# Final-norm tail: a second broadcast of the reciprocal root in PSUM for ScalarE, with its own semaphore

A Trainium2 kernel in raw Bass, reviewed for correctness before it was run.

## The reference

~~~python
import jax, jax.numpy as jnp
from jax import lax
import numpy as np
D_MODEL = 1024
BATCH = 1
SEQ = 512
DEPTH = 2
DEC_BATCH = 8
DEC_SEQ = 16
PAST_LEN = 256
CHUNK = 64
N_HEADS = 8
HEAD_DIM = 64
ATT_W = N_HEADS * HEAD_DIM
IDX_HEADS = 4
IDX_DIM = 64
TOPK_MAX = 256
CONV_W = 512
CONV_K = 3
D_FF = 2816
Q_BLOCK = 64
ROPE_THETA = 10000.0
EPS = 1e-6
NEG = -1e30
IDX_SCALE = (IDX_DIM ** -0.5) * (IDX_HEADS ** -0.5)
IN_SIZES = (ATT_W, ATT_W, ATT_W, IDX_HEADS * IDX_DIM, IDX_DIM, IDX_HEADS, CONV_W, CONV_W, CONV_W, 2 * D_MODEL)
W_IN_COLS = sum(IN_SIZES)
kernel_name = 'dsa_shortconv_macaron_stream_step'
def rms_norm(x, g):
    xf = x.astype(jnp.float32)
    y = xf * lax.rsqrt(jnp.mean(xf * xf, axis=-1, keepdims=True) + EPS)
    return (y * g.astype(jnp.float32)).astype(x.dtype)
def half_swiglu(x, g, w_up, w_down):
    h = rms_norm(x, g)
    a, b = jnp.split(h @ w_up, 2, axis=-1)
    return x + 0.5 * ((jax.nn.silu(a) * b) @ w_down)
def rope(x, pos):
    half = x.shape[-1] // 2
    freqs = ROPE_THETA ** (-jnp.arange(half, dtype=jnp.float32) / half)
    ang = pos.astype(jnp.float32)[:, None] * freqs[None, :]
    cos = jnp.cos(ang)[:, None, :]
    sin = jnp.sin(ang)[:, None, :]
    xf = x.astype(jnp.float32)
    x1, x2 = xf[..., :half], xf[..., half:]
    return jnp.concatenate([x1 * cos - x2 * sin, x1 * sin + x2 * cos], axis=-1).astype(x.dtype)
def dsa_attend(q, qi, wi, k_all, v_all, ki_all, q_pos, k_pos, top_k):
    B = q.shape[0]
    s_idx = jnp.einsum('bthd,bsd->bths', qi, ki_all).astype(jnp.float32)
    score = jnp.einsum('bths,bth->bts', jax.nn.relu(s_idx), wi.astype(jnp.float32)) * IDX_SCALE
    q_chunk = q_pos // CHUNK
    k_chunk = k_pos // CHUNK
    adm = k_chunk[None, :] <= q_chunk[:, None]
    score = jnp.where(adm[None], score, NEG)
    _, idx = lax.top_k(score, top_k)
    valid = k_chunk[idx] <= q_chunk[None, :, None]
    bidx = jnp.arange(B)[:, None, None]
    k_sel = k_all[bidx, idx]
    v_sel = v_all[bidx, idx]
    logits = jnp.einsum('bthd,btkhd->bhtk', q, k_sel).astype(jnp.float32) * (HEAD_DIM ** -0.5)
    logits = jnp.where(valid[:, None], logits, NEG)
    p = jax.nn.softmax(logits, axis=-1).astype(v_sel.dtype)
    return jnp.einsum('bhtk,btkhd->bthd', p, v_sel)
def sparse_attention(q, qi, wi, k_all, v_all, ki_all, q_pos, k_pos, top_k):
    B, T = q.shape[0], q.shape[1]
    if T <= Q_BLOCK:
        return dsa_attend(q, qi, wi, k_all, v_all, ki_all, q_pos, k_pos, top_k)
    nb = T // Q_BLOCK
    def blk(a):
        return jnp.moveaxis(a.reshape((B, nb, Q_BLOCK) + a.shape[2:]), 1, 0)
    xs = (blk(q), blk(qi), blk(wi), q_pos.reshape(nb, Q_BLOCK))
    out = lax.map(lambda s: dsa_attend(s[0], s[1], s[2], k_all, v_all, ki_all, s[3], k_pos, top_k), xs)
    return jnp.moveaxis(out, 0, 1).reshape(B, T, N_HEADS, HEAD_DIM)
def split_cols(p):
    offs = []
    acc = 0
    for s in IN_SIZES[:-1]:
        acc += s
        offs.append(acc)
    return jnp.split(p, offs, axis=-1)
def layer(x, pos, k_past, v_past, ki_past, conv_past,
          ffn1_norm, ffn1_up, ffn1_down, mix_norm, w_in, conv_w, w_branch, w_out,
          ffn2_norm, ffn2_up, ffn2_down):
    B, T, _ = x.shape
    x = half_swiglu(x, ffn1_norm, ffn1_up, ffn1_down)
    h = rms_norm(x, mix_norm)
    q, k, v, qi, ki, wi, cb, cc, cx, gates = split_cols(h @ w_in)
    q = rope(q.reshape(B, T, N_HEADS, HEAD_DIM), pos)
    k = rope(k.reshape(B, T, N_HEADS, HEAD_DIM), pos)
    v = v.reshape(B, T, N_HEADS, HEAD_DIM)
    qi = rope(qi.reshape(B, T, IDX_HEADS, IDX_DIM), pos)
    ki = rope(ki[:, :, None, :], pos)[:, :, 0, :]
    u = cc * cx
    if k_past is None:
        k_all, v_all, ki_all = k, v, ki
        k_pos = pos
        conv_prev = jnp.zeros((B, CONV_K - 1, CONV_W), u.dtype)
    else:
        k_all = jnp.concatenate([k_past, k], axis=1)
        v_all = jnp.concatenate([v_past, v], axis=1)
        ki_all = jnp.concatenate([ki_past, ki], axis=1)
        k_pos = jnp.arange(k_all.shape[1])
        conv_prev = conv_past
    top_k = min(TOPK_MAX, k_all.shape[1] // 4)
    o_att = sparse_attention(q, qi, wi, k_all, v_all, ki_all, pos, k_pos, top_k).reshape(B, T, ATT_W)
    u_pad = jnp.concatenate([conv_prev, u], axis=1)
    y_conv = conv_w[0] * u_pad[:, 0:T]
    for j in range(1, CONV_K):
        y_conv = y_conv + conv_w[j] * u_pad[:, j:j + T]
    o_conv = cb * y_conv
    y_a = o_att @ w_branch[:ATT_W]
    y_b = o_conv @ w_branch[ATT_W:]
    g_a, g_b = jnp.split(jax.nn.sigmoid(gates), 2, axis=-1)
    x = x + (g_a * y_a + g_b * y_b) @ w_out
    x = half_swiglu(x, ffn2_norm, ffn2_up, ffn2_down)
    return x, k, v, ki, u_pad[:, -(CONV_K - 1):]
def setup_inputs(seed: int = 0) -> dict:
    key = jax.random.key(seed)
    ks = jax.random.split(key, 20)
    f = jnp.float32
    def w(k, shape, fan_in):
        return jax.random.normal(k, shape, f) * (fan_in ** -0.5)
    def gain(k, shape):
        return 1.0 + 0.01 * jax.random.normal(k, shape, f)
    return {
        'x_prompt': jax.random.normal(ks[0], (BATCH, SEQ, D_MODEL), f),
        'x_sample': jax.random.normal(ks[1], (DEC_BATCH, DEC_SEQ, D_MODEL), f),
        'cache_k': jax.random.normal(ks[2], (DEPTH, DEC_BATCH, PAST_LEN, N_HEADS, HEAD_DIM), f),
        'cache_v': jax.random.normal(ks[3], (DEPTH, DEC_BATCH, PAST_LEN, N_HEADS, HEAD_DIM), f),
        'cache_kidx': jax.random.normal(ks[4], (DEPTH, DEC_BATCH, PAST_LEN, IDX_DIM), f),
        'state_conv': jax.random.normal(ks[5], (DEPTH, DEC_BATCH, CONV_K - 1, CONV_W), f),
        'ffn1_norm': gain(ks[6], (DEPTH, D_MODEL)),
        'ffn1_up': w(ks[7], (DEPTH, D_MODEL, 2 * D_FF), D_MODEL),
        'ffn1_down': w(ks[8], (DEPTH, D_FF, D_MODEL), D_FF),
        'mix_norm': gain(ks[9], (DEPTH, D_MODEL)),
        'w_in': w(ks[10], (DEPTH, D_MODEL, W_IN_COLS), D_MODEL),
        'conv_w': w(ks[11], (DEPTH, CONV_K, CONV_W), CONV_K),
        'w_branch': w(ks[12], (DEPTH, ATT_W + CONV_W, D_MODEL), ATT_W),
        'w_out': w(ks[13], (DEPTH, D_MODEL, D_MODEL), D_MODEL),
        'ffn2_norm': gain(ks[14], (DEPTH, D_MODEL)),
        'ffn2_up': w(ks[15], (DEPTH, D_MODEL, 2 * D_FF), D_MODEL),
        'ffn2_down': w(ks[16], (DEPTH, D_FF, D_MODEL), D_FF),
        'final_norm': gain(ks[17], (D_MODEL,)),
    }
def reference(x_prompt, x_sample, cache_k, cache_v, cache_kidx, state_conv,
              ffn1_norm, ffn1_up, ffn1_down, mix_norm, w_in, conv_w, w_branch, w_out,
              ffn2_norm, ffn2_up, ffn2_down, final_norm):
    pos_p = jnp.arange(x_prompt.shape[1])
    pos_s = cache_k.shape[2] + jnp.arange(x_sample.shape[1])
    xp, xs = x_prompt, x_sample
    kp, vp, kip, cp = [], [], [], []
    kss, vss, kis, cs = [], [], [], []
    for i in range(DEPTH):
        wts = (ffn1_norm[i], ffn1_up[i], ffn1_down[i], mix_norm[i], w_in[i], conv_w[i],
               w_branch[i], w_out[i], ffn2_norm[i], ffn2_up[i], ffn2_down[i])
        xp, k1, v1, ki1, c1 = layer(xp, pos_p, None, None, None, None, *wts)
        xs, k2, v2, ki2, c2 = layer(xs, pos_s, cache_k[i], cache_v[i], cache_kidx[i], state_conv[i], *wts)
        kp.append(k1); vp.append(v1); kip.append(ki1); cp.append(c1)
        kss.append(k2); vss.append(v2); kis.append(ki2); cs.append(c2)
    y_prompt = rms_norm(xp, final_norm)
    y_sample = rms_norm(xs, final_norm)
    return (y_prompt, y_sample,
            jnp.stack(kp), jnp.stack(vp), jnp.stack(kip), jnp.stack(cp),
            jnp.stack(kss), jnp.stack(vss), jnp.stack(kis), jnp.stack(cs))
_drawn_inputs = setup_inputs
def setup_inputs(seed=0):
    import zlib
    import numpy as np
    out = dict(_drawn_inputs(seed))
    spreads = {}
    factors = {'ffn1_norm': 4.025,
     'ffn2_norm': 51.784,
     'final_norm': 188.797,
     'mix_norm': 3.648,
     'cache_k': 3.185,
     'cache_v': 4.357}
    for name, (base, spread) in spreads.items():
        noise = np.random.default_rng([zlib.crc32(name.encode()), seed]).standard_normal(out[name].shape)
        drawn = base * np.exp(spread * noise) if base else spread * noise
        out[name] = __import__('jax').numpy.asarray(drawn.astype(out[name].dtype))
    for name, factor in factors.items():
        out[name] = (out[name] * factor).astype(out[name].dtype)
    return out
~~~

## The kernel before

This version failed with a data race:

~~~text
PsumBankConflict: PSUM bank conflict (core 0): Activation READ(bank) and the earlier DVE READ(bank) both use PSUM bank 4, partitions 0-31, and nothing orders them: the earlier instruction is DVE instruction #2689 and engine Activation is only synchronized with DVE instructions through #2683. Two engines may not access one 2048-byte PSUM bank within the same 32-partition quadrant at the same time, reads included and whether or not their bytes overlap (here partitions 0-127 on DVE and 0-127 on Activation): the bank is one single-ported RAM per partition and the hardware does not arbitrate. On trn2 the NEFF runs to completion and NRT reports TRAINIUM_NC_ERROR_TYPE_PSUM_COLLISION (NRT_EXEC_COMPLETED_WITH_ERR, code 1004), a colliding read can return corrupted data and a colliding Activation or DVE write is mostly dropped; measured for every pairing of a PE write, an Activation read or write and a DVE read or write in one block, clean across quadrants and across banks. Order the two with a semaphore wait, or put them on different banks. (neuron-cc's scheduler fences such pairs, in a pass concourse does not run; Tile serializes the accesses to each PSUM bank.)
[cut]
~~~

Parts that the change does not touch are left out, as marked.

~~~python
from contextlib import ExitStack
import numpy as np
import concourse.bass as bass
from concourse import mybir
D_MODEL, SEQ, DEPTH, STREAMS, NEW, PAST = 1024, 512, 2, 8, 16, 256
HEADS, HD, ATT_W = 8, 64, 512
IDX_HEADS, CONV_W, D_FF = 4, 512, 2816
EPS = 1e-6
TOP_PROMPT = min(256, SEQ // 4)
TOP_STREAM = min(256, (PAST + NEW) // 4)
P = 128
T = SEQ + STREAMS * NEW
KEYS = PAST + NEW
HALF = T // 2
KB = D_MODEL // P
TT = T // P
FB = D_FF // P
GROUPS = [8, 7, 7]
AB = ATT_W // P
CB = CONV_W // P
PLAIN = 3
SEGMENTS = [GROUPS[0] - PLAIN] + GROUPS[1:]
NP = sum(SEGMENTS)
assert all(n % 2 for n in SEGMENTS)
FIRST_PAIR = [sum(SEGMENTS[:g]) for g in range(len(SEGMENTS))]
LAST_PAIR = [FIRST_PAIR[g] + SEGMENTS[g] - 1 for g in range(len(SEGMENTS))]
FFN_WEIGHTS = 2 * FB + KB * len(GROUPS)
FFN_TILES = 2 * PLAIN + KB * len(GROUPS)
Q_AT, V_AT = 3, 3 + 2 * AB + 1
PROJ = V_AT + KB // 2 + 3 * CB
PROJ_RES = 3 + 2 * AB + 1 + 3 * CB
MIX_TILES = PROJ + 3 * KB + KB
FFN1_AT, MIX_AT, FFN2_AT = 0, FFN_TILES, FFN_TILES + MIX_TILES
GATE_AT = MIX_AT + PROJ
OUT_AT = GATE_AT + 3 * KB
WEIGHTS = 2 * FFN_WEIGHTS + MIX_TILES
TILES = 2 * FFN_TILES + MIX_TILES
MIX_RES, GATE_RES = FFN_TILES, FFN_TILES + PROJ_RES
OUT_RES, FFN2_RES = GATE_RES + 2 * KB, GATE_RES + 3 * KB
RESULTS = FFN2_RES + FFN_TILES
ALL_TILES = DEPTH * WEIGHTS
NEG = -1e30
TAKEN = -3.0e38
MASK = -float(2 ** 100)
IDX_UNITS = [(t, h) for t in (3, 2, 1) for h in range(IDX_HEADS)] + [(4, h) for h in range(IDX_HEADS)]
IDX_COLS = {1: 2 * P, 2: 3 * P, 3: 4 * P, 4: PAST + P}
SLOTS = IDX_COLS[4] + (-TOP_STREAM) % 8
ROUNDS = {1: TOP_PROMPT // 8, 2: TOP_PROMPT // 8, 3: TOP_PROMPT // 8, 4: (TOP_STREAM + 7) // 8}
NROUNDS = max(ROUNDS.values())
ATT_UNITS, ITEMS = [], []
# ... lines 51 to 56 left out
NU, NI, PAIRS = len(ATT_UNITS), len(ITEMS), HEADS // 2
ITEM_OF = [i for i, units in enumerate(ITEMS) for _ in units]
PROMPT_BEFORE = [sum(k == "prompt" for k, _, _ in ATT_UNITS[:u]) for u in range(NU)]
CONV_AT, CONV_RES = GATE_AT - 3 * CB, GATE_RES - 3 * CB
assert GATE_AT % 2 == FFN_TILES % 2 == PLAIN * 2 % 2 == TILES % 2 == RESULTS % 2 == MIX_AT % 2 == MIX_RES % 2 == CONV_AT % 2 == CONV_RES % 2 == 0
EARLY_CONV = 6
UNITS_AFTER = [0, 0, 1, 1, 1, 1, 2, 2]
SPREAD_AFTER = 1
SUM_BEFORE = 5
PART = T // 4
BEFORE_V = 5
LATE_CONV = 3 * CB - EARLY_CONV
ACT_SQUARES = 5
WARM_UP = 5
POOLED = 2
PIECES = [[] for _ in range(NU + 3)]
# ... lines 73 to 75 left out
LATE_DONE = {_s: _t for _s in range(NU + 3) for _t, _c in PIECES[_s] if _c == KB - 1}
F = mybir.dt.float32
R = mybir.dt.float32r
B16 = mybir.dt.bfloat16
ALU = mybir.AluOpType
ACT = mybir.ActivationFunctionType
AX = mybir.AxisListType.X
def build(nc, wts, x_in, gains_in, cos_in, sin_in, ident_in, bmask_in, convw_in, state_in,
          kcache_in, vcache_in, kidx_in, y_out, k_out, v_out, ki_out, conv_out):
    ctx = ExitStack()
    with ctx:
        spot = [(nc.sbuf_base + 31) // 32 * 32]
# ... lines 88 to 115 left out
        kiT = at("kiT", [P, T], F, mix_at + 10 * part)
        v_sb = at("v_sb", [P, TT, ATT_W], F, mix_at + 11 * part)
        q_lo = at("q_lo", [P, AB, T], R, mix_at)
        k_lo = at("k_lo", [P, AB, T], R, mix_at + 4 * part)
        v_lo = at("v_lo", [P, TT, ATT_W], R, mix_at + 11 * part)
        v_hi = [at(f"v_hi{i}", [P, 4, P], R, mix_at + 8 * part + 2048 * i) for i in range(2)]
        masks = at("masks", [P, 10 * P], B16, mix_at + 15 * part)
# ... lines 123 to 172 left out
        bmask, _ = new("bmask", [P, P], B16)
        ident, _ = new("ident", [P, P])
        ident_b, _ = new("ident_b", [P, P], B16)
        spread, _ = new("spread", [P, 2, HEADS, NEW], B16)
# ... lines 177 to 181 left out
        tails, _ = new("tails", [P, CB, 2 + 2 * STREAMS])
        top8, _ = new("top8", [P, 4, 8])
        wi, _ = new("wi", [P, TT, IDX_HEADS])
        pick, _ = new("pick", [P, 1])
        r_tok, _ = new("r_tok", [P, TT])
        neg_max, _ = new("neg_max", [P, 4])
        total, _ = new("total", [P, 4])
        inv, _ = new("inv", [P, 4])
        zero = total[:, 3:4]
        waited, _ = new("waited", [P, 6])
        warm = waited[:, 4:5]
        lin = [ctx.enter_context(nc.psum_tensor(f"lin{i}", [P, 2, 512], F)) for i in range(2)]
        bank = ctx.enter_context(nc.psum_tensor("bank", [P, 4, 512], F))
        logit_banks = [bank[:, 0, :], bank[:, 1, :]]
        turn_banks = [bank[:, 2, :], lin[1][:, 1, :]]
        value_banks = [lin[1][:, 0, :]] + [bank[:, i, :] for i in range(4)]
        out_banks = [bank[:, 3, :], lin[1][:, 0, :]]
        left = [bank[:, 0, 0:HALF], bank[:, 3, 0:HALF]]
        middle = [bank[:, 1, 0:HALF], lin[0][:, 0, 0:HALF]]
        right = [bank[:, 2, 0:HALF], lin[0][:, 1, 0:HALF]]
        def halves(ap):
            return ap.rearrange("p (a n) -> p a n", a=2)
        def quarters(ap):
            return ap.rearrange("p (a n) -> p a n", a=4)
        mean, root_, step_part, root_inv = [tmp[:, 2, i * PART:(i + 1) * PART] for i in range(4)]
        spread_out = bank[:, 0:4, 0:PART]
        small = [top8[:, i, 0:TT] for i in range(4)]
        last_spread = bank[:, 0:2, :].rearrange("p a n -> p (a n)")[:, 0:T]
        def res(slot):
            return lin[slot][:, :, 0:HALF]
        class Signal:
            def __init__(self, name, per_layer, ahead=0):
                self.sem = ctx.enter_context(nc.semaphore(name))
                self.per_layer, self.ahead = per_layer, ahead
            def count(self, L, k):
                return L * self.per_layer + (k + self.ahead)
        raw_in = [ctx.enter_context(nc.semaphore(f"raw_in{i}")) for i in range(2)]
        consts_in = ctx.enter_context(nc.semaphore("consts_in"))
        gains_landed = ctx.enter_context(nc.semaphore("gains_landed"))
        x_landed = [ctx.enter_context(nc.semaphore(f"x_landed{j}")) for j in range(KB)]
        hi_ready = Signal("hi_ready", TILES)
        lo_ready = Signal("lo_ready", TILES)
        tile_done = Signal("tile_done", TILES)
        evacuated = Signal("evacuated", RESULTS, 2)
        silu_done = Signal("silu_done", 2 * FB)
        silu_scaled = Signal("silu_scaled", 2 * (PLAIN - 1))
        pair_in = [Signal("pair_in_even", 32 * 2 * sum((n + 1) // 2 for n in SEGMENTS)),
                   Signal("pair_in_odd", 32 * 2 * sum(n // 2 for n in SEGMENTS))]
        sums_done = {k: Signal(f"sum_{k}", 2 * NP) for k in ("S1", "S2", "S3", "S4")}
        strip_hi_done = {k: Signal(f"hi_done_{k}", 2 * NP) for k in strip_hi}
        strip_ready = {k: Signal(f"ready_{k}", 2 * NP) for k in strip_hi}
        product_done = {k: Signal(f"done_{k}", 2 * NP) for k in ("M1", "M2", "M3", "M4", "M5", "M6", "M7")}
        u1_kept = Signal("u1_kept", 2 * NP)
        u2_kept = Signal("u2_kept", 2 * NP)
        u3_kept = Signal("u3_kept", 2 * NP)
# ... lines 237 to 248 left out
        first_squares = ctx.enter_context(nc.semaphore("first_squares"))
        more_squares = ctx.enter_context(nc.semaphore("more_squares"))
        gain_in_place = ctx.enter_context(nc.semaphore("gain_in_place"))
# ... lines 252 to 259 left out
        mean_done = Signal("mean_done", 3, 1)
        spread_done = Signal("spread_done", 3, 1)
        r_ready = Signal("r_ready", 3, 1)
        tables_in = Signal("tables_in", 32)
# ... lines 264 to 296 left out
        logits_done = Signal("logits_done", NU)
        max_done = Signal("max_done", NU)
        exp_done = Signal("exp_done", NU)
        inv_done = Signal("inv_done", NU)
        strip_done = Signal("strip_done", STREAMS)
        prob_done = Signal("prob_done", 4 * HEADS)
        turned = Signal("turned", NU)
        kq_hi = Signal("kq_hi", PAIRS)
        kq_split = Signal("kq_split", PAIRS)
        v_hi_done = Signal("v_hi_done", PAIRS)
        v_split = Signal("v_split", PAIRS)
        pT_hi = Signal("pT_hi", NU)
        pT_split = Signal("pT_split", 4 * HEADS)
        pv_done = Signal("pv_done", NI)
        o_rows_out = Signal("o_rows_out", STREAMS)
        o_rows_turned = Signal("o_rows_turned", STREAMS)
        o_kept = Signal("o_kept", NI)
        o_att_hi = Signal("o_att_hi", AB)
        o_att_lo = Signal("o_att_lo", AB)
        gate_done = Signal("gate_done", 2 * KB)
        mixed = Signal("mixed", 3 * KB, 1)
        m_hi_done = Signal("m_hi_done", KB)
        m_ready = Signal("m_ready", KB)
        v_scaled = Signal("v_scaled", 1)
        stored = Signal("stored", 16 * 3)
        tails_stored = Signal("tails_stored", 16)
        x_weighed = ctx.enter_context(nc.semaphore("x_weighed"))
        r_copied = ctx.enter_context(nc.semaphore("r_copied"))
        y_pooled = ctx.enter_context(nc.semaphore("y_pooled"))
        y_scaled = ctx.enter_context(nc.semaphore("y_scaled"))
        y_stored = ctx.enter_context(nc.semaphore("y_stored"))
        ident_in_place = ctx.enter_context(nc.semaphore("ident_in_place"))
        ones_set = ctx.enter_context(nc.semaphore("ones_set"))
        def hidden_of(q):
            f, k = divmod(q, NP)
            return f * FB + PLAIN + k
        def pairs_landed(L, q):
            f, k = divmod(q, NP)
            g = max(g for g in range(len(SEGMENTS)) if FIRST_PAIR[g] <= k)
            i = k - FIRST_PAIR[g]
            side = i % 2
            per_ffn = sum((n + 1 - side) // 2 for n in SEGMENTS)
            before = sum((n + 1 - side) // 2 for n in SEGMENTS[:g])
            return pair_in[side].sem, pair_in[side].count(L, 32 * (f * per_ffn + before + i // 2 + 1))
        block = ctx.enter_context(nc.Block())
        NCONST = 2
        @block.sync
        def _(sp):
            for j in range(KB):
                if j in (0, 2):
                    s = j // 2
                    sp.dma_start(w_raw[:, s, :], wts[s]).then_inc(raw_in[s], 16)
                sp.dma_start(x[:, j, :], x_in[:, j, :]).then_inc(x_landed[j], 16)
            for dst, src in ((ident[:, :], ident_in), (bmask_f[:, :], bmask_in)):
                sp.dma_start(dst, src).then_inc(consts_in, 16)
            def load(L, n, weight, after_odd=None):
# ... lines 353 to 409 left out
        def _(pool):
# ... lines 411 to 420 left out
            def normalise(L, u):
                n = unit_columns(u)
                pool.wait_ge(inv_done.sem, inv_done.count(L, u + 1))
                p_ = probs[u % 3][:, 0:n]
                nc.gpsimd.tensor_tensor(p_, p_, inv[:, u % 3:u % 3 + 1].to_broadcast([P, n]),
                                        ALU.mult).then_inc(prob_done.sem, 1)
            def weigh_past(L, ct):
                st, sc, first = state[:, ct, :, :], past[:, ct, :, :], past[:, CB, :, 0:1]
                w = [convw[:, ct, i:i + 1].unsqueeze(2).to_broadcast([P, STREAMS, 2 - i]) for i in range(2)]
                if ct == 0:
                    pool.wait_ge(layer_in.sem, layer_in.count(L, 48))
# ... lines 432 to 478 left out
            for L in range(DEPTH):
# ... lines 480 to 521 left out
                ffn(L, 1, FFN2_AT)
            pool.wait_ge(r_copied, 1)
            pool.wait_ge(x_weighed, POOLED)
            for j in range(POOLED):
                nc.gpsimd.tensor_tensor(x[:, j, :], x[:, j, :], r[:, :], ALU.mult).then_inc(y_pooled, 1)
        @block.tensor
        def _(pe):
            def passes(out, s, c, rhs_hi, rhs_lo, first, last):
                whi, wlo = w_hi[:, s, c * P:(c + 1) * P], w_lo[:, s, c * P:(c + 1) * P]
                for n, (w, a) in enumerate(((whi, rhs_hi), (whi, rhs_lo), (wlo, rhs_hi))):
                    for half in range(2):
                        ins = nc.tensor.matmul(out[:, half, :], w, a[:, half * HALF:(half + 1) * HALF],
                                               start=first and n == 0, stop=last and n == 2)
                return ins
# ... lines 536 to 558 left out
            def value_tile(L, j):
                n = MIX_AT + V_AT + j
                pe.wait_ge(lo_ready.sem, lo_ready.count(L, n + 1))
                for c in range(2):
                    w = [z[:, n % 2, c * ATT_W:(c + 1) * ATT_W] for z in (w_hi, w_lo)]
                    for t in range(TT):
                        tok = [z[:, 2 * j + c, t * P:(t + 1) * P] for z in (h_hi, h_lo)]
                        for i, (a, b) in enumerate(((0, 0), (0, 1), (1, 0))):
                            ins = nc.tensor.matmul(value_banks[t], tok[a], w[b], start=j == c == i == 0,
                                                   stop=2 * j + c == KB - 1 and i == 2)
                ins.then_inc(tile_done.sem, 1)
            def sum_squares(L, p):
                pe.wait_ge(acc_done.sem, acc_done.count(L, p * KB))
                for g in range(4):
                    ins = nc.tensor.matmul(bank[32 * g:32 * g + 32, 2, 0:PART], ones[:, 0:1].to_broadcast([P, 32]),
                                           acc[:, g * PART:(g + 1) * PART], start=True, stop=True)
                ins.then_inc(sum_done.sem, 1)
            def sum_last_squares():
                for i, part_ in enumerate((acc, sq)):
                    if i == 0:
                        pe.wait_ge(acc_done.sem, acc_done.count(DEPTH - 1, 3 * KB - 1))
                    else:
                        pe.wait_ge(sq_done.sem, sq_done.count(DEPTH - 1, 3 * KB))
                    for t in range(TT):
                        ins = nc.tensor.matmul(bank[:, 2, t:t + 1], part_[:, t * P:(t + 1) * P], ones[:, 0:1],
                                               start=i == 0, stop=True, skip_group_check=True)
                ins.then_inc(sum_done.sem, 1)
            def spread_last():
                pe.wait_ge(newton.sem, newton.count(DEPTH, 0))
                for t in range(TT):
                    ins = nc.tensor.matmul(last_spread[:, t * P:(t + 1) * P], small[3][:, t:t + 1].to_broadcast([P, P]),
                                           ident[:, :], start=True, stop=True)
                ins.then_inc(spread_done.sem, 1)
            def sum_first_squares(j):
                if j < ACT_SQUARES:
                    pe.wait_ge(first_squares, j + 1)
                else:
                    pe.wait_ge(more_squares, j + 1 - ACT_SQUARES)
                for g in range(4):
                    ins = nc.tensor.matmul(bank[32 * g:32 * g + 32, 2, 0:PART], ones[:, 0:1].to_broadcast([P, 32]),
                                           squares[:, j, g * PART:(g + 1) * PART], start=j == 0, stop=j == KB - 1)
                if j == KB - 1:
                    ins.then_inc(sum_done.sem, 1)
            def opening_pair():
                def half_products(s, w, a, c, first=False, last=False):
                    for half in range(2):
                        ins = nc.tensor.matmul(lin[s][:, half, 0:HALF], w[:, s, c * P:(c + 1) * P],
                                               a[:, c, half * HALF:(half + 1) * HALF], start=first, stop=last)
                    return ins
                for c in range(KB):
                    pe.wait_ge(h_hi_done.sem, h_hi_done.count(0, c + 1 - KB))
                    for s in range(2):
                        if c == 0:
                            pe.wait_ge(hi_ready.sem, hi_ready.count(0, s + 1))
                        half_products(s, w_hi, h_hi, c, first=c == 0)
                    pe.wait_ge(h_ready.sem, h_ready.count(0, c + 1 - KB))
                    for s in range(2):
                        half_products(s, w_hi, h_lo, c)
                    if c >= 4:
                        sum_first_squares(c - 4)
# ... lines 619 to 627 left out
            def spread_r(L, p):
                pe.wait_ge(newton.sem, newton.count(L, 5 * p))
                for g in range(4):
                    rows = slice(32 * g, 32 * g + 32)
                    ins = nc.tensor.matmul(bank[:, g, 0:PART], pick[rows, 0:1].to_broadcast([32, P]),
                                           root_inv[rows, :], start=True, stop=True)
                ins.then_inc(spread_done.sem, 1)
            def second_linear(L, n, m, p):
                blocks = iter(range(KB))
# ... lines 637 to 640 left out
            def product(L, q, i, name):
# ... lines 642 to 651 left out
                for c in range(4):
                    for n, (a, b) in enumerate(((0, 0), (0, 1), (1, 0))):
                        ins = nc.tensor.matmul(out, w[a][:, c * P:(c + 1) * P], tokens[b][:, c, :],
                                               start=opens and c == n == 0, stop=c == 3 and n == 2,
                                               skip_group_check=True)
                ins.then_inc(product_done[name].sem, 1)
            def m1(L, q, i):
# ... lines 659 to 740 left out
            def idx_unit(L, u):
                t, h = IDX_UNITS[u]
                out = bank[:, u % 4, :]
                if u >= 4:
                    pe.wait_ge(relu_done.sem, relu_done.count(L, u - 3))
                rows = qi_both[:, h, (t - 1) * P:t * P]
                if t < 4:
                    nc.tensor.matmul(out[:, 0:IDX_COLS[t]], rows, ki_hi[:, 0:IDX_COLS[t]], start=True, stop=False)
                    ins = nc.tensor.matmul(out[:, 0:IDX_COLS[t]], rows, ki_lo[:, 0:IDX_COLS[t]],
                                           start=False, stop=True)
                else:
                    pe.wait_ge(qi_placed.sem, qi_placed.count(L, h + 1))
                    for pair in range(4):
                        cols = slice(32 * pair, 32 * pair + 32)
                        nc.tensor.matmul(out[cols, 0:PAST], qi_diag[:, h % 2, cols], ki_cache[:, pair, :],
                                         start=True, stop=True)
                    nc.tensor.matmul(out[:, PAST:PAST + P], rows, ki_hi[:, SEQ:T], start=True, stop=False)
                    ins = nc.tensor.matmul(out[:, PAST:PAST + P], rows, ki_lo[:, SEQ:T], start=False, stop=True)
                ins.then_inc(idx_products.sem, 1)
            def logits(L, u):
                kind, a, h = ATT_UNITS[u]
                if kind == "stream":
# ... lines 763 to 767 left out
                    rows = spread[:, a % 2, :, :].rearrange("p h t -> p (h t)")
                    nc.tensor.matmul(out[:, 0:KEYS], rows, s_mask[:, :], start=True, stop=False)
                    for c in range(AB):
                        cols = slice(32 * c, 32 * c + 32)
                        ins = nc.tensor.matmul(out[cols, 0:KEYS], q_diag[:, a % 2, cols],
                                               k_cache[(a + 1) % 2][:, c, :], start=False, stop=True)
                    ins.then_inc(logits_done.sem, 1)
                else:
# ... lines 776 to 780 left out
                    for i, (qi, ki) in enumerate(((0, 0), (1, 0), (0, 1))):
                        for par in range(2):
                            lane = slice(64 * par, 64 * par + 64)
                            ins = nc.tensor.matmul(logit_banks[(u + par) % 2][:, 0:n], q[qi][lane, rows],
                                                   k[ki][lane, 0:n], start=i == 0, stop=i == 2)
                            if i == 2:
                                ins.then_inc(logits_done.sem, 1)
            def turn(L, u):
# ... lines 789 to 797 left out
                for c in range(blocks_of(u)):
                    src = strips[:, b % 2, :] if kind == "stream" and c == 2 else probs[u % 3][:, c * P:(c + 1) * P]
                    ins = nc.tensor.transpose(turn_banks[u % 2][:, c * P:(c + 1) * P], src, ident[:, :])
                ins.then_inc(turned.sem, 1)
            def weigh(L, item):
# ... lines 803 to 808 left out
                if kind == "stream":
                    pe.wait_ge(pT_hi.sem, pT_hi.count(L, u + 1))
                    for b in range(nb):
                        for c in range(AB):
                            v = (v_cache[(a + 1) % 2][:, b * ATT_W + c * P:b * ATT_W + (c + 1) * P] if b < 2
                                 else v_sb[:, TT - 1, c * P:(c + 1) * P])
                            ins = nc.tensor.matmul(out[c * 32:(c + 1) * 32, 0:P],
                                                   pT_s[:, b * P + c * 32:b * P + (c + 1) * 32], v,
                                                   start=b == 0, stop=b == nb - 1)
                else:
# ... lines 819 to 821 left out
                    for b in range(nb):
                        hi, lo = v_hi[pair % 2][:, b, :], v_lo[:, b, pair * P:(pair + 1) * P]
                        for i, (v, part_) in enumerate(((hi, 0), (hi, 1), (lo, 0))):
                            ins = nc.tensor.matmul(out[:, 0:2 * P], v,
                                                   pT[a][:, b, part_, :, :].rearrange("p two q -> p (two q)"),
                                                   start=b == i == 0, stop=b == nb - 1 and i == 2)
                ins.then_inc(pv_done.sem, 1)
            def turn_rows(L, u):
                b = ATT_UNITS[u][1]
                pe.wait_ge(o_rows_out.sem, o_rows_out.count(L, b + 1))
                nc.tensor.transpose(out_banks[ITEM_OF[u] % 2][:, P:2 * P], o_rows[:, :],
                                    ident[:, :]).then_inc(o_rows_turned.sem, 1)
            pe.wait_ge(ones_set, 1)
            for _ in range(WARM_UP):
                nc.tensor.matmul(bank[:, 3, :], ones[:, 0:1].to_broadcast([P, P]), ones[:, 0:1].to_broadcast([P, 512]),
                                 start=True, stop=True)
            for L in range(DEPTH):
                ffn(L, 0, FFN1_AT, 0)
# ... lines 840 to 866 left out
                pe.wait_ge(r_ready.sem, r_ready.count(L, 1))
                for t in range(TT):
                    nc.tensor.matmul(bank[:, 3, t:t + 1], r[0:1, t * P:(t + 1) * P], ones[0:1, 0:1],
                                     start=True, stop=True)
                for t in range(TT):
                    ins = nc.tensor.transpose(bank[:, 2, IDX_HEADS * t:IDX_HEADS * (t + 1)],
                                              wiT[64:64 + IDX_HEADS, t * P:(t + 1) * P],
                                              ident[64:64 + IDX_HEADS, 64:64 + IDX_HEADS])
                ins.then_inc(turned_wi.sem, 1)
                blocks = iter(UNITS_AFTER)
# ... lines 877 to 917 left out
                with pe.Fori(0, KB // 2) as jj:
                    pe.wait_ge(evacuated.sem, evacuated.count(L, GATE_RES))
                    for j2 in range(2):
# ... lines 921 to 933 left out
                        for part_ in range(2):
                            for c in range(AB):
                                b = part_ * AB + c
                                ins = passes(bank[:, 2 * part_:2 * part_ + 2, 0:HALF], ring, b,
                                             g_hi[:, b, :], g_lo[:, b, :], c == 0, c == AB - 1)
                        ins.then_inc(tile_done.sem, 1)
# ... lines 940 to 950 left out
        def _(act):
# ... lines 952 to 963 left out
            def root(L, p):
                act.wait_ge(mean_done.sem, mean_done.count(L, p))
                to, src = (small[1], small[0]) if (L, p) == (DEPTH - 1, 3) else (root_, mean)
                nc.scalar.activation(to, src, ACT.Sqrt).then_inc(root_done.sem, 1)
            def closing(L, n0, m0, p, next_q=None):
                for j in range(KB):
# ... lines 970 to 981 left out
                    if next_q and j == KB - 3:
                        hi_strip(*next_q, 0, "S4", early=True)
                if more:
                    split(L, n0 + KB + 1)
# ... lines 986 to 1109 left out
            def relu(L, u):
                n = IDX_COLS[IDX_UNITS[u][0]]
                act.wait_ge(idx_products.sem, idx_products.count(L, u + 1))
                if u >= 2:
                    act.wait_ge(idx_added.sem, idx_added.count(L, u - 1))
                nc.scalar.activation(prob[:, u % 2, 0:n], bank[:, u % 4, 0:n], ACT.Relu).then_inc(relu_done.sem, 1)
            def qi_hi(L, c):
                act.wait_ge(roped.sem, roped.count(L, c + 1))
# ... lines 1118 to 1134 left out
            def place_q(L, b):
# ... lines 1136 to 1144 left out
                nc.scalar.activation(spread[:, b % 2, :, :],
                                     ident_b[:, NEW * b:NEW * (b + 1)].unsqueeze(1).to_broadcast([P, HEADS, NEW]),
                                     ACT.Copy).then_inc(q_placed.sem, 1)
            def exps(L, u):
# ... lines 1149 to 1208 left out
            root(0, 0)
            hi_strip(0, 0, 0, "S4", early=True)
            for L in range(DEPTH):
                ffn(L, 0, FFN1_AT, 0)
# ... lines 1213 to 1325 left out
                    if step % 5 == 4 and step // 5 + 2 < STREAMS:
                        act.wait_ge(pv_done.sem, pv_done.count(L, 3 * (step // 5) + 1))
                        load_cache(L, step // 5 + 2)
                    if step - 1 in LATE_DONE:
                        split(L, CONV_AT + EARLY_CONV + LATE_DONE[step - 1] + 2)
                    if step - 2 in LATE_DONE:
                        conv_result(CONV_AT + EARLY_CONV + LATE_DONE[step - 2], CONV_RES + EARLY_CONV + LATE_DONE[step - 2], 0)
                    if step - 3 in LATE_DONE:
                        conv_result(CONV_AT + EARLY_CONV + LATE_DONE[step - 3], CONV_RES + EARLY_CONV + LATE_DONE[step - 3], 1)
                conv_hi(CB - 1)
                act.wait_ge(tails_kept.sem, tails_kept.count(L, CB))
                act.dma_start(conv_out[L], tails[:, :, :]).then_inc(tails_stored.sem, 16)
                act.wait_ge(o_kept.sem, o_kept.count(L, NI))
                for c in range(AB):
                    nc.scalar.activation(g_hi[:, c, :], qT[:, c, :], ACT.Copy).then_inc(o_att_hi.sem, 1)
                with act.Fori(0, KB // 2) as jj:
                    for j2 in range(2):
                        for s in range(2):
                            split(L, GATE_AT + 3 * j2 + s + 2, jj, 6)
                            act.wait_ge(evacuated.sem, evacuated.count(L, GATE_RES + 1 + 2 * j2 + s + 4 * jj))
                            nc.scalar.activation(tmp[:, s, :], tmp[:, s, :], ACT.Sigmoid).then_inc(gate_done.sem, 1)
                        split(L, GATE_AT + 3 * j2 + 4, jj, 6)
                        act.wait_ge(mixed.sem, mixed.count(L, 3 * j2 + 3 + 6 * jj))
                        nc.scalar.activation(m_hi[:, 2 * jj + j2, :], tmp[:, 2, :], ACT.Copy).then_inc(m_hi_done.sem, 1)
                closing(L, OUT_AT, OUT_RES, 2, (L, NP))
                act.wait_ge(tails_stored.sem, tails_stored.count(L, 16))
                ffn(L, 1, FFN2_AT, FFN2_RES)
            act.wait_ge(spread_done.sem, spread_done.count(DEPTH, 0))
            nc.scalar.activation(r[:, :], last_spread, ACT.Copy).then_inc(r_copied, 1)
            for j in range(POOLED, KB):
                act.wait_ge(y_scaled, j - POOLED + 1)
                act.dma_start(y_out[:, j * T:(j + 1) * T], x[:, j, :]).then_inc(y_stored, 16)
            act.wait_ge(y_stored, 16 * KB)
        @block.vector
        def _(dve):
            def leave(L, n, m, s, out, scaled_by, factor=None):
                dve.wait_ge(tile_done.sem, tile_done.count(L, n + 1))
                if factor is None:
                    ins = nc.vector.tensor_tensor(halves(out), res(s), halves(scaled_by), ALU.mult)
                else:
                    ins = nc.vector.scalar_tensor_tensor(out=halves(out), in0=res(s), scalar=factor,
                                                         in1=halves(scaled_by), op0=ALU.mult, op1=ALU.mult)
                ins.then_inc(evacuated.sem, 1)
            def arm(norm):
                nc.vector.memset(acc[:, :], 0.0)
                nc.vector.tensor_copy(gain[:, :], gains[:, bass.ds(norm * KB, KB)]).then_inc(armed.sem, 1)
            def lo_block(L, p, j):
                dve.wait_ge(h_hi_done.sem, h_hi_done.count(L, (p - 1) * KB + j + 1))
                nc.vector.scalar_tensor_tensor(out=h_lo[:, j, :], in0=x[:, j, :], scalar=gain[:, j:j + 1],
                                               in1=h_hi[:, j, :].bitcast(F), op0=ALU.mult,
                                               op1=ALU.subtract).then_inc(h_ready.sem, 1)
            def norm_block(L, p, j):
                if (L, p) == (DEPTH - 1, 3):
                    if j == KB - 1:
                        return
                else:
# ... lines 1382 to 1384 left out
            def reciprocal_root(L, p):
                k = 5 * (p - 1)
                last = (L, p) == (DEPTH - 1, 3)
                mean_, root, step_, inv_ = small if last else (mean, root_, step_part, root_inv)
                dve.wait_ge(sum_done.sem, sum_done.count(L, p))
                nc.vector.tensor_scalar(mean_, bank[:, 2, 0:TT if last else PART], 1.0 / D_MODEL, EPS,
                                        ALU.mult, ALU.add).then_inc(mean_done.sem, 1)
                dve.wait_ge(root_done.sem, root_done.count(L, p))
# ... lines 1393 to 1401 left out
            def take_r(L, p):
                dve.wait_ge(spread_done.sem, spread_done.count(L, p))
                nc.vector.tensor_copy(quarters(r[:, :]), spread_out).then_inc(r_ready.sem, 1)
            def closing(L, n0, m0, p, factor, next_q=None):
# ... lines 1406 to 1715 left out
            def row_max(L, u):
                kind, a, _ = ATT_UNITS[u]
                n = unit_columns(u)
                mask = zero[:, 0:1].to_broadcast([P, n]) if kind == "stream" else masks[:, a * n // 2:a * n // 2 + n]
                if u >= 3:
                    dve.wait_ge(turned.sem, turned.count(L, u - 2))
# ... lines 1722 to 1793 left out
            nc.vector.tensor_copy(bmask[:, :], bmask_f[:, :])
            nc.vector.tensor_copy(ident_b[:, :], ident[:, :]).then_inc(ident_in_place, 1)
            dve.wait_ge(ident_in_place, 1)
            first_strips(0, 0)
# ... lines 1798 to 1802 left out
            for L in range(DEPTH):
# ... lines 1804 to 1815 left out
                dve.wait_ge(tables_in.sem, tables_in.count(L, 32))
                dve.wait_ge(spread_done.sem, spread_done.count(L, 1))
                nc.vector.tensor_tensor(quarters(cos_t[:, :]), quarters(cos_t[:, :]), spread_out,
                                        ALU.mult).then_inc(tables_scaled.sem, 1)
# ... lines 1820 to 1840 left out
                def take_wi():
                    dve.wait_ge(turned_wi.sem, turned_wi.count(L, 1))
                    nc.vector.tensor_copy(r_tok[:, :], bank[:, 3, 0:TT]).then_inc(r_turned.sem, 1)
                    dve.wait_ge(r_turned.sem, r_turned.count(L, 1))
                    nc.vector.scalar_tensor_tensor(
                        out=wi[:, :, :], in0=bank[:, 2, 0:TT * IDX_HEADS].rearrange("p (t h) -> p t h", t=TT),
                        scalar=(64 ** -0.5) * (IDX_HEADS ** -0.5),
                        in1=r_tok[:, :].unsqueeze(2).to_broadcast([P, TT, IDX_HEADS]),
                        op0=ALU.mult, op1=ALU.mult).then_inc(wi_ready.sem, 1)
                take_wi()
# ... lines 1851 to 1881 left out
                dve.wait_ge(tile_done.sem, tile_done.count(L, n))
                for t in range(TT):
                    ins = nc.vector.tensor_scalar(v_sb[:, t, :], value_banks[t], r_tok[:, t:t + 1], None, ALU.mult)
                    if t == 0:
# ... lines 1886 to 1949 left out
                with dve.Fori(0, KB // 2) as jj:
                    for j2 in range(2):
# ... lines 1952 to 1954 left out
                        dve.wait_ge(tile_done.sem, tile_done.count(L, GATE_AT + 3 * j2 + 3 + 6 * jj))
                        nc.vector.tensor_tensor(halves(tmp[:, 0, :]), bank[:, 0:2, 0:HALF], halves(tmp[:, 0, :]),
                                                ALU.mult).then_inc(mixed.sem, 1)
                        nc.vector.tensor_tensor(halves(tmp[:, 1, :]), bank[:, 2:4, 0:HALF], halves(tmp[:, 1, :]),
# ... lines 1959 to 1965 left out
                ffn(L, 1, FFN2_AT, FFN2_RES)
            dve.wait_ge(spread_done.sem, spread_done.count(DEPTH, 0))
            for j in range(POOLED, KB):
                nc.vector.scalar_tensor_tensor(out=x[:, j, :], in0=x[:, j, :], scalar=gain[:, j:j + 1], in1=last_spread,
# ... lines 1970 to 1975 left out
def kernel(x_prompt, x_sample, cache_k, cache_v, cache_kidx, state_conv, ffn1_norm, ffn1_up, ffn1_down,
# ... lines 1977 to 2038 left out
    pos = np.concatenate([np.arange(SEQ), np.tile(PAST + np.arange(NEW), STREAMS)]).astype(f32)
    angle = (pos[None, :] * freqs[:, None]).astype(f32).astype(np.float64)
    cos = np.tile(np.cos(angle), (4, 1)).astype(f32)
    sin = np.tile(np.concatenate([-np.sin(angle), np.sin(angle)]), (2, 1)).astype(f32)
# ... lines 2043 to 2064 left out
    for name, v_ in arrays.items():
        maps[name] = np.ascontiguousarray(v_)
        args.append(nc.dram_tensor(name, v_.shape, F, kind="ExternalInput").ap())
    for name, shape in outs.items():
        args.append(nc.dram_tensor(name, shape, F, kind="ExternalOutput").ap())
# ... lines 2070 to 2083 left out
~~~

## The change

The last RMS norm spreads the per-token reciprocal root over all partitions in PSUM. VectorE scales most output blocks from it, and ScalarE copies it to SBUF so that GpSimd can scale the first two blocks. In the earlier version both engines read the same banks unordered. TensorE now makes the spread twice, in `bank[:, 0:2]` for VectorE and in `bank[:, 2:4]` for ScalarE, and signals the second with `spread_again`, so the two readers never share a bank.

~~~diff
--- before.py
+++ after.py
@@ -205,9 +205,9 @@
             return ap.rearrange("p (a n) -> p a n", a=4)
         mean, root_, step_part, root_inv = [tmp[:, 2, i * PART:(i + 1) * PART] for i in range(4)]
         spread_out = bank[:, 0:4, 0:PART]
         small = [top8[:, i, 0:TT] for i in range(4)]
-        last_spread = bank[:, 0:2, :].rearrange("p a n -> p (a n)")[:, 0:T]
+        last_spread, spread_copy = [bank[:, i:i + 2, :].rearrange("p a n -> p (a n)")[:, 0:T] for i in (0, 2)]
         def res(slot):
             return lin[slot][:, :, 0:HALF]
         class Signal:
             def __init__(self, name, per_layer, ahead=0):
@@ -320,8 +320,9 @@
         v_scaled = Signal("v_scaled", 1)
         stored = Signal("stored", 16 * 3)
         tails_stored = Signal("tails_stored", 16)
         x_weighed = ctx.enter_context(nc.semaphore("x_weighed"))
+        spread_again = ctx.enter_context(nc.semaphore("spread_again"))
         r_copied = ctx.enter_context(nc.semaphore("r_copied"))
         y_pooled = ctx.enter_context(nc.semaphore("y_pooled"))
         y_scaled = ctx.enter_context(nc.semaphore("y_scaled"))
         y_stored = ctx.enter_context(nc.semaphore("y_stored"))
@@ -584,12 +585,13 @@
                                                start=i == 0, stop=True, skip_group_check=True)
                 ins.then_inc(sum_done.sem, 1)
             def spread_last():
                 pe.wait_ge(newton.sem, newton.count(DEPTH, 0))
-                for t in range(TT):
-                    ins = nc.tensor.matmul(last_spread[:, t * P:(t + 1) * P], small[3][:, t:t + 1].to_broadcast([P, P]),
-                                           ident[:, :], start=True, stop=True)
-                ins.then_inc(spread_done.sem, 1)
+                for out, signal in ((last_spread, spread_done.sem), (spread_copy, spread_again)):
+                    for t in range(TT):
+                        ins = nc.tensor.matmul(out[:, t * P:(t + 1) * P], small[3][:, t:t + 1].to_broadcast([P, P]),
+                                               ident[:, :], start=True, stop=True)
+                    ins.then_inc(signal, 1)
             def sum_first_squares(j):
                 if j < ACT_SQUARES:
                     pe.wait_ge(first_squares, j + 1)
                 else:
@@ -1349,10 +1351,10 @@
                         nc.scalar.activation(m_hi[:, 2 * jj + j2, :], tmp[:, 2, :], ACT.Copy).then_inc(m_hi_done.sem, 1)
                 closing(L, OUT_AT, OUT_RES, 2, (L, NP))
                 act.wait_ge(tails_stored.sem, tails_stored.count(L, 16))
                 ffn(L, 1, FFN2_AT, FFN2_RES)
-            act.wait_ge(spread_done.sem, spread_done.count(DEPTH, 0))
-            nc.scalar.activation(r[:, :], last_spread, ACT.Copy).then_inc(r_copied, 1)
+            act.wait_ge(spread_again, 1)
+            nc.scalar.activation(r[:, :], spread_copy, ACT.Copy).then_inc(r_copied, 1)
             for j in range(POOLED, KB):
                 act.wait_ge(y_scaled, j - POOLED + 1)
                 act.dma_start(y_out[:, j * T:(j + 1) * T], x[:, j, :]).then_inc(y_stored, 16)
             act.wait_ge(y_stored, 16 * KB)
~~~

## The check

The check is the build for the chip, then a run in the instruction-level simulator with its race detector on. The run must end, and the outputs must be finite and agree with the reference within bounds. The ways it can end:

A. it passes
B. a data race: two accesses to the same memory (SBUF, PSUM or DRAM) that nothing orders, a PSUM bank conflict among them
C. a semaphore race: a wait that different increments can meet, or an increment or clear that is not ordered with a wait and can change what the wait sees
D. deadlock or hang: instructions wait on each other for ever, whether the build finds the cycle, the simulator stops, or the run times out
E. NaN or inf turns up in an output or on the way
F. wrong values: finite, but they differ from the reference by more than the check allows
G. a read of memory that was never written or still holds another tile's data, or an access out of bounds
H. the build refuses the kernel: no space, an operand or instruction that the hardware rules do not allow, or a check of the builder such as low-precision accumulation
I. the chip stops the program with an error

## The review, before the run

**The reported conflict.** `lin[0]`, `lin[1]` and `bank` take banks 0-1, 2-3 and 4-7. `last_spread` is 640 columns, covering all of bank 4 and 128 columns of bank 5. `spread_copy` covers all of bank 6 and 128 columns of bank 7. VectorE reads 4 and 5, ScalarE reads 6 and 7, and TensorE fills 6 and 7 while VectorE may already be reading 4 and 5. No bank is shared, so the collision is closed.

**Reuse of banks 6 and 7.** Bank 6 held the sums read by `reciprocal_root`. That read raises `mean_done`, ScalarE's `root` waits for it and raises `root_done`, VectorE waits and goes on to `newton`, and `spread_last` opens with `pe.wait_ge(newton.sem, newton.count(DEPTH, 0))`. The read therefore precedes the new writes. Earlier FFN readers of `right[0]` (bank 6) and `left[1]` (bank 7), on VectorE or ScalarE, lie before that chain in their own queues. Safe.

**Semaphore counts.** `spread_done` has `per_layer` 3 and `ahead` 1, so `count(2, 0)` is 7. The increments are one opening spread plus three per layer, with `spread_last` standing in for the seventh; `ins.then_inc(signal, 1)` sits outside the `t` loop, so this total is unchanged. `spread_again` rises once and is awaited at 1. No cycle arises, because TensorE waits on nothing after `newton`.

**Shapes and operands.** Each matmul writes 128 columns, and `t = 4` starts exactly on the next bank, so none crosses a boundary. The product of broadcast `small[3][:, t]` and `ident` puts token n's value in column n of every partition. Each spread matmul is a complete group, so repeated `start=True` does no harm here. Every column read was written.

**`r`, the GpSimd blocks and the stores.** `spread_again` comes later on TensorE than the old signal, so every earlier ordering still holds. GpSimd waits for `r_copied` and `x_weighed`. The `y_stored` wait is for the full total. One more semaphore should fit.

**The value being spread.** The earlier run stopped at the conflict, so it gives no evidence that the output values were right. `sum_last_squares` forms five sums in columns 0 to 4 of bank 6. It first runs all five `t` on `acc`, then all five on `sq`, with `start=i == 0` and `skip_group_check=True`.

The Trainium skill's PSUM page ("PSUM — Partial Sum Buffer") says that a starting matmul clears the written-bits of the whole 2 KiB bank on the quadrants it writes, leaving the data in place. A later non-starting matmul overwrites wherever the bit is clear.

Traced with numbers:
- On the `acc` pass, `t = 0` sets column 0's bit.
- `t = 1` clears the bank's bits and sets only column 1, and so on up to `t = 4`. After the pass only column 4's bit is set.
- On the `sq` pass with `start=False`, columns 0 to 3 have clear bits, so `sq` replaces the `acc` sum there. Only column 4 adds.

`acc` is awaited at `3 * KB - 1` and `norm_block` returns at `j == KB - 1` for the last norm. So `acc` holds seven blocks and `sq` holds the eighth. The 512 prompt tokens get a mean over 128 channels divided by 1024, about one eighth of the true value. The reciprocal root comes out near 2.8 times too large. `y_prompt` would be finite and far off, while the streams in `t = 4` stay right.

The other accumulations shown avoid this. `value_tile`, `passes` and the prompt `logits` keep interleaved groups in separate banks, and `sum_first_squares` and `sum_squares` use separate quadrants. The skipped group check means the simulator would not object.

**Least trusted place:** `start=i == 0` inside the `t` loop of `sum_last_squares`. It is harmless only if the simulator clears bits for the written columns alone.

Chances: A 0.25, B 0.06, C 0.02, D 0.02, E 0.01, F 0.61, G 0.01, H 0.02, I 0.00.

Forecast: F.

## The result

The version gave wrong values.

~~~text
output 0 (1, 512, 1024): relative error 1.846e+00 (under 2e-2 is asked for); farthest at (0, 398, 317): 2621.077392578125 for 815.1510009765625
output 1 (8, 16, 1024): relative error 3.840e-06 (under 2e-2 is asked for); farthest at (0, 8, 784): 27.837329864501953 for 27.840913772583008
output 2 (2, 1, 512, 8, 64): relative error 2.231e-06 (under 2e-2 is asked for); farthest at (1, 0, 274, 0, 55): -3.7077841758728027 for -3.7078418731689453
output 3 (2, 1, 512, 8, 64): relative error 2.234e-06 (under 2e-2 is asked for); farthest at (1, 0, 453, 5, 23): -0.532012939453125 for -0.5320675373077393
output 4 (2, 1, 512, 64): relative error 2.239e-06 (under 2e-2 is asked for); farthest at (1, 0, 477, 5): -2.7651920318603516 for -2.7652430534362793
output 5 (2, 1, 2, 512): relative error 3.297e-06 (under 2e-2 is asked for); farthest at (1, 0, 1, 417): -43.537559509277344 for -43.537811279296875
output 6 (2, 8, 16, 8, 64): relative error 2.304e-06 (under 2e-2 is asked for); farthest at (1, 0, 0, 7, 31): 2.3296058177948 for 2.329662799835205
output 7 (2, 8, 16, 8, 64): relative error 2.317e-06 (under 2e-2 is asked for); farthest at (1, 0, 0, 1, 11): -1.259282112121582 for -1.2592241764068604
output 8 (2, 8, 16, 64): relative error 2.313e-06 (under 2e-2 is asked for); farthest at (1, 7, 8, 24): -7.608088970184326 for -7.6081366539001465
output 9 (2, 8, 2, 512): relative error 3.291e-06 (under 2e-2 is asked for); farthest at (1, 4, 1, 116): -36.712562561035156 for -36.71215057373047
~~~

## The repair

A later version passed the same check. Against the failing version:

~~~diff
--- before.py
+++ after.py
@@ -315,18 +315,20 @@
         o_att_lo = Signal("o_att_lo", AB)
         gate_done = Signal("gate_done", 2 * KB)
         mixed = Signal("mixed", 3 * KB, 1)
         m_hi_done = Signal("m_hi_done", KB)
         m_ready = Signal("m_ready", KB)
         v_scaled = Signal("v_scaled", 1)
         stored = Signal("stored", 16 * 3)
         tails_stored = Signal("tails_stored", 16)
         x_weighed = ctx.enter_context(nc.semaphore("x_weighed"))
+        seven_summed = ctx.enter_context(nc.semaphore("seven_summed"))
+        seven_weighed = ctx.enter_context(nc.semaphore("seven_weighed"))
         spread_again = ctx.enter_context(nc.semaphore("spread_again"))
         r_copied = ctx.enter_context(nc.semaphore("r_copied"))
         y_pooled = ctx.enter_context(nc.semaphore("y_pooled"))
         y_scaled = ctx.enter_context(nc.semaphore("y_scaled"))
         y_stored = ctx.enter_context(nc.semaphore("y_stored"))
         ident_in_place = ctx.enter_context(nc.semaphore("ident_in_place"))
         ones_set = ctx.enter_context(nc.semaphore("ones_set"))
         def hidden_of(q):
             f, k = divmod(q, NP)
@@ -575,21 +577,21 @@
                                            acc[:, g * PART:(g + 1) * PART], start=True, stop=True)
                 ins.then_inc(sum_done.sem, 1)
             def sum_last_squares():
                 for i, part_ in enumerate((acc, sq)):
                     if i == 0:
                         pe.wait_ge(acc_done.sem, acc_done.count(DEPTH - 1, 3 * KB - 1))
                     else:
                         pe.wait_ge(sq_done.sem, sq_done.count(DEPTH - 1, 3 * KB))
                     for t in range(TT):
-                        ins = nc.tensor.matmul(bank[:, 2, t:t + 1], part_[:, t * P:(t + 1) * P], ones[:, 0:1],
-                                               start=i == 0, stop=True, skip_group_check=True)
-                ins.then_inc(sum_done.sem, 1)
+                        ins = nc.tensor.matmul(bank[:, 2 + i, t:t + 1], part_[:, t * P:(t + 1) * P], ones[:, 0:1],
+                                               start=True, stop=True)
+                    ins.then_inc((seven_summed, sum_done.sem)[i], 1)
             def spread_last():
                 pe.wait_ge(newton.sem, newton.count(DEPTH, 0))
                 for out, signal in ((last_spread, spread_done.sem), (spread_copy, spread_again)):
                     for t in range(TT):
                         ins = nc.tensor.matmul(out[:, t * P:(t + 1) * P], small[3][:, t:t + 1].to_broadcast([P, P]),
                                                ident[:, :], start=True, stop=True)
                     ins.then_inc(signal, 1)
             def sum_first_squares(j):
                 if j < ACT_SQUARES:
@@ -1382,21 +1384,30 @@
                         return
                 else:
                     lo_block(L, p, j)
                 dve.wait_ge(sq_done.sem, sq_done.count(L, (p - 1) * KB + j + 1))
                 nc.vector.tensor_tensor(acc[:, :], acc[:, :], sq[:, :], ALU.add).then_inc(acc_done.sem, 1)
             def reciprocal_root(L, p):
                 k = 5 * (p - 1)
                 last = (L, p) == (DEPTH - 1, 3)
                 mean_, root, step_, inv_ = small if last else (mean, root_, step_part, root_inv)
-                dve.wait_ge(sum_done.sem, sum_done.count(L, p))
-                nc.vector.tensor_scalar(mean_, bank[:, 2, 0:TT if last else PART], 1.0 / D_MODEL, EPS,
-                                        ALU.mult, ALU.add).then_inc(mean_done.sem, 1)
+                if last:
+                    dve.wait_ge(seven_summed, 1)
+                    nc.vector.tensor_scalar(step_, bank[:, 2, 0:TT], 1.0 / D_MODEL, EPS,
+                                            ALU.mult, ALU.add).then_inc(seven_weighed, 1)
+                    dve.wait_ge(seven_weighed, 1)
+                    dve.wait_ge(sum_done.sem, sum_done.count(L, p))
+                    nc.vector.scalar_tensor_tensor(out=mean_, in0=bank[:, 3, 0:TT], scalar=1.0 / D_MODEL, in1=step_,
+                                                   op0=ALU.mult, op1=ALU.add).then_inc(mean_done.sem, 1)
+                else:
+                    dve.wait_ge(sum_done.sem, sum_done.count(L, p))
+                    nc.vector.tensor_scalar(mean_, bank[:, 2, 0:PART], 1.0 / D_MODEL, EPS,
+                                            ALU.mult, ALU.add).then_inc(mean_done.sem, 1)
                 dve.wait_ge(root_done.sem, root_done.count(L, p))
                 nc.vector.reciprocal(inv_, root).then_inc(newton.sem, 1)
                 dve.wait_ge(newton.sem, newton.count(L, k + 1))
                 nc.vector.tensor_tensor(step_, inv_, inv_, ALU.mult).then_inc(newton.sem, 1)
                 dve.wait_ge(newton.sem, newton.count(L, k + 2))
                 nc.vector.tensor_tensor(step_, step_, mean_, ALU.mult).then_inc(newton.sem, 1)
                 dve.wait_ge(newton.sem, newton.count(L, k + 3))
                 nc.vector.tensor_scalar(step_, step_, -0.5, 1.5, ALU.mult, ALU.add).then_inc(newton.sem, 1)
                 dve.wait_ge(newton.sem, newton.count(L, k + 4))
~~~

## Which parts matter

Each of these was run through the same check:

- only the part of the repair at lines 324 to 324 (from `spread_again = ctx.enter_context(nc.semaphore("spread_again"))`) of the failing version: gave wrong values, as before
- the repair without its part at lines 584 to 586 (from `ins = nc.tensor.matmul(bank[:, 2, t:t + 1], part_[:, t * P:(t + 1) * P`) of the failing version: deadlocked ("DeadlockException: Deadlock detected! / simulate(): machine quiescent with 43 timeline(s) still parked — deadlock: /   core 0 I-1047: parked on SemWait { wait: SyncWait { sync_type: semaphore, id: 240, ant_name: Some("y_pooled"), wait_mode: sem_ge_imm, wait_value: Some(1), wait_reg: None }, receive_overhead_ns: 0 }")
- the repair without its part at lines 1391 to 1393 (from `dve.wait_ge(sum_done.sem, sum_done.count(L, p))`) of the failing version: gave wrong values ("output 0 (1, 512, 1024): relative error 6.992e-02 (under 2e-2 is asked for); farthest at (0, 379, 904): -875.2860107421875 for -788.9475708007812 / output 1 (8, 16, 1024): relative error 6.933e-02 (under 2e-2 is asked for); farthest at (5, 8, 719): -1031.527587890625 for -958.5628051757812 / output 2 (2, 1, 512, 8, 64): relative error 2.231e-06 (under 2e-2 is asked for); farthest at (1, 0, 274, 0, 55): -3.7077841758728027 for -3.7078418731689453")

## Why

The fault is in `sum_last_squares`, which the change did not touch. Its five per-token sums share one bank, in columns `bank[:, 2, t:t + 1]`. All five are opened on `acc` before any of them is finished on `sq`.

The start flag `start=i == 0` is true for every `t` of the first pass. As the review cites from the Trainium skill's PSUM page, a starting matmul clears the written-bits of the whole bank in the quadrants it writes and leaves the data. Each output here covers all 128 partitions, so every quadrant is affected.

1. In the `acc` pass, `t = 0` writes column 0 and sets its bit. Each following `t` clears the bank's bits and sets only its own column. After `t = 4`, only column 4's bit is set.
2. In the `sq` pass nothing starts. Columns 0 to 3 have clear bits, so the `sq` sum replaces the `acc` sum. Column 4 adds.

`norm_block` returns at `j == KB - 1` for the last norm, so `acc` holds seven blocks and `sq` holds the eighth. The prompt tokens (`t` 0 to 3) get a mean square from one block in eight. The reciprocal root is then about sqrt(8) = 2.83 times too large, an excess of 1.83.

The tool prints 1.846 for output 0. At the farthest element 2621.08 / 815.15 = 3.22, which means that token's last block holds about a tenth of its energy. The streams sit in `t = 4`, and output 1 agrees to 3.840e-06. Outputs 2 to 9 do not pass through the final norm and agree too.

The change does cure the earlier bank conflict, since this run reached the comparison. That conflict had stopped the earlier version before its values were compared, and the same `sum_last_squares` was already in it.

The repair puts the two passes in separate banks, `bank[:, 2 + i, t:t + 1]`, each matmul a complete group with `start=True, stop=True`. No sum depends any longer on a bit that a neighbour may clear. VectorE then adds the halves: `step_` takes the seven-block sum times 1/1024 plus `EPS`, and `mean_` adds the eighth block from `bank[:, 3, 0:TT]`. This removes the cause and is not a silenced check. It also drops `skip_group_check=True`.

The runs of parts show that the two code parts belong together:

- The semaphore declarations alone leave the values wrong, as before.
- Without the TensorE part, the run deadlocks. `seven_summed` is raised only in that part. VectorE waits for it in `reciprocal_root`, and the waiter printed, on `y_pooled`, lies later in the chain. This run says nothing about values.
- Without the VectorE part, only bank 6 is read, so the mean is about 7/8 of the true one. sqrt(8/7) is 1.069, and the tool prints 6.992e-02 for output 0 and 6.933e-02 for output 1. The streams are now wrong too, as expected once no column holds all eight blocks.

`seven_weighed` orders VectorE's write of `step_` before its read of it. No run drops it alone. The evidence does not show whether the simulator would have objected without `skip_group_check=True` in the failing version.

## On a chip

It would do harm on a chip. The Trainium skill's PSUM page reports, as measured on trn2, that a second starting matmul in the same bank and quadrant makes the first group's next non-starting matmul overwrite its partial sum, and that no error is raised. The prompt output would be silently too large; no chip run is shown.

## The review in hindsight

The review was right, in both letter and cause. The deciding step was to distrust the value being spread and not only the spread itself: "The earlier run stopped at the conflict, so it gives no evidence that the output values were right." It then traced the written-bits column by column and predicted that "Only column 4 adds" while the prompt columns are replaced. That gave a factor near 2.8 for `y_prompt` with the streams intact, and the printed errors match on both counts.

Its list of accumulations that avoid the trouble does not mention `product`, the other place printed with `skip_group_check=True`. The agreement of outputs 1 to 9 shows no harm there, but that flag was the natural thing to search for.

## What to carry to other kernels

When several accumulation groups sit in different columns of one PSUM bank, write out the written-bits after each starting matmul. Where the groups also share quadrants, opening each with a starting matmul and finishing them later keeps only the last opened one's partial sum. Two ways to consider are a bank per pass, with each matmul a complete group and the sums added afterwards, or, for groups in disjoint columns, starting only the first matmul issued in that bank and quadrant; check the bits again for either. After a run that stopped on a race, treat the values as unchecked and trace the unchanged code that feeds the repaired part.
